# A change to a kernel

A Trainium2 kernel in raw Bass. Each change is traced through the code before it is run; then its result is given, and at the end why.

## The inputs

From the reference program:

~~~python
D_MODEL = 2048
BATCH = 1
SEQ = 256
DEPTH = 2
SSM_GROUP = 16
SSM_STATE = 64
SSM_GROUPS = D_MODEL // SSM_GROUP
HEAD_DIM = 128
N_HEADS = D_MODEL // HEAD_DIM
D_FF = 11 * D_MODEL // 4
CONV_WIDTH = 3
BLOCK_Q = 128
N_A_LAYERS = max(1, DEPTH // 2)
N_B_LAYERS = DEPTH - N_A_LAYERS
N_MOD = 6
NORM_EPS = 1e-6
STEP_MIN = 1e-3
STEP_MAX = 1e-1
FORGET_BIAS_MEAN = 3.0
kernel_name = "yoco_s5_fox_convffn_adaln"
~~~

The reference program's inputs, by name, type and shape:

~~~text
x: float32 [1, 256, 2048]
c: float32 [1, 2048]
mod_w: float32 [2, 2048, 12288]
mod_b: float32 [2, 12288]
norm_mix_g: float32 [2, 2048]
norm_ffn_g: float32 [2, 2048]
ssm_w_in: float32 [1, 2048, 2048]
ssm_log_step: float32 [1, 128]
ssm_a_re: float32 [1, 128, 64]
ssm_a_im: float32 [1, 128, 64]
ssm_b_re: float32 [1, 128, 64, 16]
ssm_b_im: float32 [1, 128, 64, 16]
ssm_c_re: float32 [1, 128, 16, 64]
ssm_c_im: float32 [1, 128, 16, 64]
ssm_d: float32 [1, 128, 16]
ssm_glu_w: float32 [1, 2048, 2048]
ssm_glu_b: float32 [1, 2048]
ssm_w_out: float32 [1, 2048, 2048]
kv_mod_w: float32 [2048, 4096]
kv_mod_b: float32 [4096]
kv_norm_g: float32 [2048]
kv_w: float32 [2048, 4112]
forget_b: float32 [16]
attn_w_q: float32 [1, 2048, 2048]
attn_w_out: float32 [1, 2048, 2048]
ffn_w_up: float32 [2, 2048, 11264]
ffn_conv_w: float32 [2, 3, 11264]
ffn_conv_b: float32 [2, 11264]
ffn_w_down: float32 [2, 5632, 2048]
final_norm_g: float32 [2048]
~~~

## The kernel

This version passes the check below. Parts that the changes do not touch are left out, as marked.

~~~python
from contextlib import ExitStack
import concourse.bass as bass
from concourse import mybir
F32 = mybir.dt.float32
F32R = mybir.dt.float32r
ALU = mybir.AluOpType
ACT = mybir.ActivationFunctionType
AX_X = mybir.AxisListType.X
P = 128
D = 2048
S = 256
KT = D // P
TB = S // P
FF = 11 * D // 4
FT = FF // P
HEADS = 16
GROUPS, STATE, GW = 128, 64, 16
# ... lines 18 to 21 left out
ROUND = 12582912.0
TWO_PI_1 = 6.28125
# ... lines 24 to 30 stand in the diff
GU = KT // UK
DU = FT // UK
SH_M0, SC_M0, G_M0, SH_F0, SC_F0, G_F0, SH_KV, SC_KV, SH_M1, SC_M1, G_M1, SH_F1, SC_F1, G_F1 = range(14)
U_IN = 0
U_GLU = U_IN + 2 * GU
U_OUT = U_GLU + 2 * GU
U_UP0 = U_OUT + 2 * GU
U_DOWN0 = U_UP0 + 11 * GU
U_K = U_DOWN0 + 2 * DU
U_V = U_K + 2 * GU
U_Q = U_V + 2 * GU
U_AO = U_Q + 2 * GU
U_UP1 = U_AO + 2 * GU
U_DOWN1 = U_UP1 + 11 * GU
U_END = U_DOWN1 + 2 * DU
XG = KT
XD0 = XG + 2 * GU + KT
XD1 = XD0 + 2 * DU + 3 * KT
# ... lines 49 to 59 stand in the diff
            emit(i * step, j)
def trunk(nc, x, c, mod_w, mod_b, norm_mix_g, norm_ffn_g, ssm_w_in, ssm_log_step, ssm_a_re, ssm_a_im,
# ... lines 62 to 65 left out
    with ctx:
        top = [16512]
        def sb(name, shape, dt=F32, at=None):
            n = 2 if dt == mybir.dt.bfloat16 else 4
            for d in shape[1:]:
                n *= d
            if at is None:
                at = top[0]
                top[0] += (n + 31) // 32 * 32
# ... lines 75 to 83 stand in the diff
        h = sb("h", [P, 2, KT, S], F32R)
        big_at = top[0]
        big = sb("big", [P, 3, KT, S])
        acc_at = top[0]
        mod_acc = sb("mod_acc", [P, D])
        ones = sb("ones", [P, P])
# ... lines 90 to 96 left out
        cT = sb("cT", [P, KT])
        half_pi = sb("half_pi", [P, 1])
        eps = sb("eps", [P, 1])
        scr_at = top[0]
# ... lines 101 to 103 left out
        def gain(n, kt=None):
            return gains[:, n * KT:(n + 1) * KT] if kt is None else gains[:, n * KT + kt:n * KT + kt + 1]
        u_t = big[:, 0]
# ... lines 107 to 109 left out
        ffg = sb("ffg", [P, 48, S], at=big_at)
# ... lines 111 to 122 left out
        prod = sb("prod", [P, 4, 2, S], at=scr_at)
        yb = sb("yb", [P, 2, S], at=scr_at + 8192)
# ... lines 125 to 130 stand in the diff
        fc = sb("fc", [P, 4, S], at=scr_at + 1536)
        fw_raw = sb("fw_raw", [P, KT, HEADS], at=scr_at + 5632)
# ... lines 133 to 135 left out
        att = sb("att", [P, 4, 384], at=scr_at + 5632)
        att_t = sb("att_t", [P, 2, 384], at=scr_at + 5632 + 6144)
# ... lines 138 to 144 stand in the diff
        x_loaded, nat_loaded, ab_loaded, bc_loaded, fw_loaded = (
            sem("x_loaded"), sem("nat_loaded"), sem("ab_loaded"), sem("bc_loaded"), sem("fw_loaded"))
        consts, silu_done, rest_loaded, b_loaded, c_loaded = (
            sem("consts"), sem("silu_done"), sem("rest_loaded"), sem("b_loaded"), sem("c_loaded"))
        prep_red, gs_done, fc_zero, iota_done, zhi_done, zlo_done, x_out, copied, f_act = (
            sem("prep_red"), sem("gs_done"), sem("fc_zero"), sem("iota_done"), sem("zhi_done"), sem("zlo_done"), sem("x_out"), sem("copied"), sem("f_act"))
        turned, turned_out = sem("turned"), sem("turned_out")
        prep_act, prep_dve, bar_done = sem("prep_act"), sem("prep_dve"), sem("bar_done")
# ... lines 153 to 159 stand in the diff
        s_sg, s_zg = sem("s_sg"), sem("s_zg")
        conv_act, conv_1, conv_2, silu_c, ffg_done = (
            sem("conv_act"), sem("conv_1"), sem("conv_2"), sem("silu_c"), sem("ffg_done"))
        fw_split, f_sum, f_evac, f_turn, f_step, f_cum, sel_done, mask_done = (
            sem(n) for n in ("fw_split", "f_sum", "f_evac", "f_turn", "f_step", "f_cum", "sel_done", "mask_done"))
        a_s, a_masked, a_max, a_neg, a_exp, a_rec, a_p, a_t, a_tc, a_o, a_ohi, a_olo = (
            sem(f"a_{n}") for n in ("s", "masked", "max", "neg", "exp", "rec", "p", "t", "tc", "o", "ohi", "olo"))
        o_scaled, o_turned, o_copied, stored = sem("o_scaled"), sem("o_turned"), sem("o_copied"), sem("stored")
        block = ctx.enter_context(nc.Block())
        def rows(w):
            return w.rearrange("(t p) n -> p t n", p=P)
        w_in_v, glu_v, w_out_v = rows(ssm_w_in[0]), rows(ssm_glu_w[0]), rows(ssm_w_out[0])
# ... lines 172 to 174 left out
        mod_v = [rows(mod_w[0]), rows(kv_mod_w), rows(mod_w[1])]
        def mod_section(s):
            return (0, s) if s < SH_KV else (1, s - SH_KV) if s < SH_M1 else (2, s - SH_M1)
# ... lines 178 to 191 stand in the diff
            def load_pair(wv, col, base, s=None):
                for g in range(2):
                    def one(k, j):
                        load_w(lambda r: wv[:, bass.ds(k * UK + (j * UK + r), 1), col + UC * g:col + UC * (g + 1)], base + GU * g + j, k)
                        if s is not None:
                            load_m(s, GU * g + j, k)
# ... lines 198 to 204 left out
            def load_down(layer, base, sections=None):
                for g in range(2):
                    def one(k, j, m):
                        load_w(lambda r: down_v[layer][:, bass.ds(k * UK + (j * UK + r), 1), UC * g:UC * (g + 1)], base + DU * g + j, k)
                        if m:
                            load_m(sections[g], j, k)
# ... lines 211 to 233 stand in the diff
                load_up(0, i + 1, U_UP0 + 16, i * 16, s=(SH_KV, i))
            with sp.Fori(0, 2) as i:
# ... lines 236 to 251 left out
        N_BATCH = 30
        @block.gpsimd
        def _(pool):
# ... lines 255 to 287 left out
            pool.wait_ge(turned_out, N_BATCH)
            s5(0)
            with pool.Fori(1, 8) as m:
                s5(m)
            def gate(g, base):
                pool.wait_ge(silu_c, g + (base + 1))
                pool.tensor_tensor(ffg[:, bass.ds(g * 4, 4)], conv[:, 0:4], conv[:, 4:8], ALU.mult).then_inc(ffg_done, 1)
            with pool.Fori(0, 11) as g:
                gate(g, 0)
            pool.wait_ge(ffg_done, 11)
            pool.memset(fc[:, :, :], 0.0).then_inc(fc_zero, 1)
# ... lines 299 to 312 left out
        def _(act):
# ... lines 314 to 366 left out
                    turn_out(B_CT + 4 * n + b, c_t[:, n, 4 * b:4 * b + 4].rearrange("p t s -> p (t s)"), scale=(1.0, -1.0)[n])
            for n in range(2):
# ... lines 369 to 382 stand in the diff
                act.wait_ge(mod_ready, shift + 1)
                def one(k, j):
                    act.wait_ge(scaled, k + (KT * n + j + 1))
# ... lines 386 to 399 stand in the diff
                def f(g):
                    act.wait_ge(w_used, base + GU * (g + 1))
                    src = psum[:, 4 * g:4 * g + 4]
                    if len(dst(g).shape) == 4:
# ... lines 404 to 413 stand in the diff
                ge(act, s_prod, m * 8 + 2 * (q - 1))
                act.wait_ge(s_r, m * 4 + (q + 1))
# ... lines 416 to 420 left out
            def s5(m):
# ... lines 422 to 424 left out
                act.activation(u_t[:, bass.ds(m * 2, 2)], yb[:, :], ACT.Gelu_apprx_tanh).then_inc(s_g, 1)
            s5(0)
# ... lines 427 to 439 stand in the diff
                        t = 4 * b + j
                        act.activation(big[:, 1, 8 * g + t], psum[:, 4 * g + t // 2, S * (t % 2):S * (t % 2 + 1)], ACT.Sigmoid,
                                       bias=gain(GLUB, 8 * g + t)).then_inc(s_sg, 1)
                for b in range(2):
# ... lines 444 to 453 stand in the diff
                    act.wait_ge(w_used, g * GU + (up_base + GU))
                    for t in range(8):
                        tile = g * 4 + (t if t < 4 else t - 4 + FT)
                        a = act.activation(conv[:, t], psum[:, bank + t // 2, S * (t % 2):S * (t % 2 + 1)], ACT.Identity,
# ... lines 458 to 492 stand in the diff
            plain_pair(U_K, copy_out(U_K, 2, lambda g: big[:, 0, 8 * g:8 * g + 8].rearrange("p (b t) s -> p b (t s)", b=4)))
            plain_pair(U_V, copy_out(U_V, 4, lambda g: v_nat[:, :, UC * g:UC * g + UC].rearrange("p t (b n) -> p t b n", b=2)))
# ... lines 495 to 502 left out
            def heads(i):
# ... lines 504 to 509 left out
                for e in range(4):
                    act.wait_ge(a_t, i * 4 + (e + 1))
                    ge(act, a_o, i * 4 + (e - 1))
                    act.activation(att_t[:, e % 2], psum[:, 4 + e % 2, 0:384], ACT.Copy).then_inc(a_tc, 1)
# ... lines 514 to 516 left out
            def out_hi(i, e):
                act.wait_ge(a_o, i * 4 + (e + 1))
                act.activation(h[:, 0, bass.ds(i * 4 + e, 1)], psum[:, 6 + e % 2, 0:S].unsqueeze(1), ACT.Copy).then_inc(a_ohi, 1)
# ... lines 520 to 529 stand in the diff
        @block.vector
# ... lines 531 to 548 stand in the diff
                dve.tensor_tensor(modT[:, bass.ds(sdyn + s, 1)], psum[:, bank, 0:KT].unsqueeze(1),
# ... lines 550 to 567 stand in the diff
            mod_add(SH_M0, 1)
            RE, IM, DRE, DIM, MAG, TURN, SIN, COS, K1, K2, FR, FI = range(12)
            seen = [0]
            def pd(ins):
                ins.then_inc(prep_dve, 1)
# ... lines 573 to 623 left out
            for n, (a, b, op) in enumerate(((0, 1, ALU.subtract), (1, 0, ALU.add))):
                if n:
                    dve.wait_ge(bar_done, 4)
                dve.tensor_tensor(b_tmp[:, 0], b_raw[:, a], f_r, ALU.mult).then_inc(bar_done, 1)
                dve.tensor_tensor(b_tmp[:, 1], b_raw[:, b], f_i, ALU.mult).then_inc(bar_done, 1)
# ... lines 629 to 631 left out
                    dve.tensor_tensor(b_bar[r, n, :, g, :], b_tmp[r, 0], b_tmp[r, 1], op).then_inc(bar_done, 1)
                mod_add(SH_M0, 6 + n)
# ... lines 634 to 643 stand in the diff
                if sums is not None:
                    i, bank = sums
# ... lines 646 to 658 left out
                def scale_x(k, j):
                    dve.scalar_tensor_tensor(out=buf[:, bass.ds(k + j, 1)], in0=xT[:, bass.ds(k + j, 1)], scalar=gain_of(k + j),
                                             in1=rstd[:, :].unsqueeze(1), op0=ALU.mult, op1=ALU.mult).then_inc(scaled, 1)
                def rest(k, j):
                    dve.wait_ge(xhi_done, k + (XN[n] + j + 1))
                    dve.scalar_tensor_tensor(out=h[:, 1, bass.ds(k + j, 1)], in0=buf[:, bass.ds(k + j, 1)],
                                             scalar=modT[:, shift, bass.ds(k + j, 1)], in1=h[:, 0, bass.ds(k + j, 1)].bitcast(F32),
                                             op0=ALU.add, op1=ALU.subtract).then_inc(xlo_done, 1)
# ... lines 667 to 686 stand in the diff
                    dve.wait_ge(w_used, base + units * (g + 1))
                    dve.wait_ge(mod_ready, section + 1)
                    for t in range(8):
# ... lines 690 to 700 stand in the diff
                dve.wait_ge(s_v, m * 4 + (q + 1))
# ... lines 702 to 750 left out
            with dve.Fori(1, 8) as m:
                s5(m)
# ... lines 753 to 759 stand in the diff
                    dve.wait_ge(s_sg, t + 4)
                    dve.tensor_tensor(big[:, 1, t:t + 4], big[:, 1, t:t + 4], big[:, 0, t:t + 4], ALU.mult).then_inc(s_zg, 1)
                for b in range(2):
# ... lines 763 to 784 stand in the diff
                norm(n, sq, scale, shift, NF0 + layer, sums)
                def taps(g, bank):
                    for b in range(4):
                        dve.wait_ge(conv_act, g * 4 + (4 * gbase + b + 1))
                        for lag, tap, done in ((1, 1, conv_1), (2, 0, conv_2)):
                            if lag == 2:
                                dve.wait_ge(conv_1, g * 4 + (4 * gbase + b + 1))
                            for t in (2 * b, 2 * b + 1):
                                tile = g * 4 + (t if t < 4 else t - 4 + FT)
                                c0 = S * (t % 2)
                                ins = dve.scalar_tensor_tensor(
                                    out=conv[:, t, lag:], in0=psum[:, bank + b, c0:c0 + S - lag],
                                    scalar=convT[:, layer, tap, bass.ds(tile, 1)], in1=conv[:, t, lag:], op0=ALU.mult, op1=ALU.add)
# ... lines 798 to 836 stand in the diff
            pair(U_K, none, SC_F1)
            pair(U_V, none, G_F1)
            dve.wait_ge(f_sum, 1)
            dve.tensor_copy(f_nat[:, :, :], psum[:, 0, 0:TB * HEADS].rearrange("p (t n) -> p t n", t=TB)).then_inc(f_evac, 1)
            dve.wait_ge(f_turn, 1)
            dve.wait_ge(fc_zero, 1)
            dve.tensor_scalar(fc[0:HEADS, 0], psum[0:HEADS, 1, 0:S], fb[:, :], None, ALU.add).then_inc(f_step, 1)
# ... lines 844 to 855 left out
            def heads(i):
# ... lines 857 to 864 left out
                for e in range(4):
# ... lines 866 to 868 left out
                    for tb, (c0, c1) in enumerate(((0, P), (P, 3 * P))):
                        ins = dve.tensor_scalar(att[:, e, c0:c1], att[:, e, c0:c1], stat[:, 2, e, tb:tb + 1], None, ALU.mult)
                    ins.then_inc(a_p, 1)
                for e in range(4):
                    dve.wait_ge(a_ohi, i * 4 + (e + 1))
                    hd = bass.ds(i * 4 + e, 1)
                    dve.tensor_tensor(h[:, 1, hd], psum[:, 6 + e % 2, 0:S].unsqueeze(1), h[:, 0, hd].bitcast(F32),
                                      ALU.subtract).then_inc(a_olo, 1)
            dve.wait_ge(mask_done, 3)
            heads(0)
# ... lines 879 to 885 stand in the diff
            mm = lambda out, a, b, start=False: pe.matmul(out, a, b, start=start, stop=False, skip_group_check=True)
            def turn(b, blocks, ready=None):
                if ready is not None:
                    pe.wait_ge(*ready)
                ge(pe, turned_out, b - 7)
                c0 = 0
                for src in blocks:
                    n = src.shape[0]
                    ins = pe.transpose(psum[0:src.shape[1], b % 8, c0:c0 + n], src, ident[0:n, 0:n])
                    c0 += n
                ins.then_inc(turned, 1)
            def mod_sum(s, bank, sdyn=0):
                pe.wait_ge(mod_used, sdyn * KT + KT * (s + 1))
                for kt in range(KT):
                    ins = mm(psum[:, bank, kt:kt + 1], mod_acc[:, P * kt:P * (kt + 1)], ones[:, 0:1], kt == 0)
# ... lines 901 to 916 left out
                                            for i in range(4)], (bar_done, 4 * n + 4))
# ... lines 918 to 934 stand in the diff
                        c0 = k * UC + P * t
                        wh, wl = w_hi[:, sl, c0:c0 + P], w_lo[:, sl, c0:c0 + P]
                        acc = psum[:, bank + t // 2, S * (t % 2):S * (t % 2 + 1)]
                        mm(acc, wh, x_hi, first and k == 0 and t % 2 == 0)
# ... lines 939 to 964 stand in the diff
                b = 4 + 2 * (q % 2)
                ge(pe, s_rotm, m * 4 + (q - 1))
                n = m * 2 + q // 2
                for part in range(2):
                    for e in range(2):
                        r = slice(32 * (2 * (q % 2) + e), 32 * (2 * (q % 2) + e) + 32)
                        ins = mm(psum[:, b + e, S * part:S * (part + 1)], b_t[r, part, n], u_t[r, n], part == 0)
                ins.then_inc(s_bu, 1)
            def outputs(m, q):
# ... lines 974 to 976 left out
                for half in range(2):
                    pe.wait_ge(s_prod, m * 8 + (2 * q + half + 1))
                    for e in range(2):
                        r = slice(32 * (2 * (q % 2) + e), 32 * (2 * (q % 2) + e) + 32)
                        for i in range(2):
                            ins = mm(psum[r, q // 2, 0:S], c_t[:, half, n, r], prod[:, 2 * half + i, e],
                                     half == 0 and i == 0)
                    ins.then_inc(s_y, 1)
# ... lines 985 to 990 left out
            pe.wait_ge(copied, 2)
# ... lines 992 to 1009 stand in the diff
                        h_group(up_base + GU * g, 4 * g, dyn=p * 16)
                    if sections:
                        mod_sum(sections[0], 0, p)
# ... lines 1013 to 1030 stand in the diff
                        acc = [psum[:, bank + 2 * tb + e] for e in range(2)]
                        wh, wl = ([w[:, sl, k * UC + 512 * e:k * UC + 512 * (e + 1)] for e in range(2)] for w in (w_hi, w_lo))
# ... lines 1033 to 1036 left out
                        for e in range(2):
                            ins = mm(acc[e], x_lo, wh[e])
# ... lines 1039 to 1058 left out
            def heads(i):
# ... lines 1060 to 1077 left out
                def values(e):
# ... lines 1079 to 1082 left out
                    mm(psum[:, 6 + e % 2, P:S], v_h[1], att_t[:, e % 2, S:3 * P]).then_inc(a_o, 1)
# ... lines 1084 to 1088 left out
            pe.wait_ge(copied, 8)
            pe.wait_ge(sel_done, 2)
# ... lines 1091 to 1099 stand in the diff
                for j in range(4):
                    ins = pe.transpose(psum[:, b % 4, P * j:P * (j + 1)], big[:, 0, 4 * (b % 4) + j, P * (b // 4):P * (b // 4 + 1)],
                                       ident[:, :])
                ins.then_inc(o_turned, 1)
# ... lines 1104 to 1122 left out
~~~

## The check

Each version is built for the chip and then run in the instruction-level simulator with its race detector on. The run must end, and the outputs must be finite and agree with the reference within bounds. A version can fail by a data race, a semaphore race, a deadlock, NaN or inf, wrong values, a read of memory that it has not written, or a refusal by the build. The simulator fills memory that was never written with NaN and refuses most reads of bytes that still belong to an earlier tile. The race detector takes semaphore waits and drains, with what follows from them, as order. Queue order serves between TensorE's matmuls and transposes, except in the row-tile case below; on another engine it does not order a compute instruction's write after an earlier compute instruction's read, whatever the distance. It also counts as data races, when nothing orders them, two engines on one PSUM bank and 32-partition quadrant, reads included; two matmuls from different row tiles of one tiling mode into one bank and quadrant; and two Pool instructions in which different Q7 cores both read or both write the same 16 partitions, the cores being counted from each operand's start partition. A wait on an engine's compute instruction covers its earlier compute instructions. Most reads of SBUF or PSUM bytes last written under another tensor's name are refused, padding included.

## Change 1, to the kernel above

~~~diff
--- before.py
+++ after.py
@@ -24,7 +24,7 @@
 TWO_PI_2 = 0.0019340515136718750
 TWO_PI_3 = 2 * PI - TWO_PI_1 - TWO_PI_2
 MASKED = -1.0e30
-NRAW, NSPLIT, NMOD = 4, 2, 2
+NW, NMOD, LEAD = 4, 2, 3
 UK = 2
 UC = 1024
 WF = UK * UC
@@ -49,11 +49,15 @@
 XN = (0, XG + 2 * GU, XD0 + 2 * DU, XD0 + 2 * DU + KT, XD0 + 2 * DU + 2 * KT)
 BANK_DOWN = (0, 4)
 PREP_DVE = 22
+FIRST = 2 * KT
 def flat(ap):
     return ap.rearrange("p a n -> p (a n)")
 def ge(eng, sem, value):
     if not (isinstance(value, int) and value <= 0):
         eng.wait_ge(sem, value)
+def ring(slots, i):
+    t = (12 if slots == 2 else 0) + 2 * (i % slots)
+    return slice(t, t + 2)
 def steps(eng, n, step, emit):
     with eng.Fori(0, n // step) as i:
         for j in range(step):
@@ -75,9 +79,11 @@
             return nc.alloc_sbuf_tensor_at(name, shape, dt, offset=at)
         def sem(name):
             return ctx.enter_context(nc.semaphore(name))
-        w_raw = sb("w_raw", [P, NRAW, WF])
-        w_hi = sb("w_hi", [P, NSPLIT, WF], F32R)
-        w_lo = sb("w_lo", [P, NSPLIT, WF], F32R)
+        raw_at = top[0]
+        w_raw = sb("w_raw", [P, NW, WF])
+        w_lo = sb("w_lo", [P, NW, WF], F32R, at=raw_at)
+        w_hi = sb("w_hi", [P, NW, WF], F32R)
+        first = sb("first", [P, NW, 2, D], at=raw_at)
         m_raw = sb("m_raw", [P, NMOD, D])
         xT = sb("xT", [P, KT, S])
         h_at = top[0]
@@ -125,6 +131,7 @@
         arg = sb("arg", [P, 2, 2, S], at=scr_at + 10240)
         prm = sb("prm", [P, 4, ST], at=scr_at + 14336)
         iota = sb("iota", [P, S], at=scr_at + 15360)
+        sqb = sb("sqb", [P, 8, S], at=scr_at + 8192)
         conv = sb("conv", [P, 8, S], at=scr_at)
         sel = sb("sel", [P, HEADS, P], at=acc_at)
         mask = sb("mask", [P, 384], at=scr_at)
@@ -138,7 +145,7 @@
         stat = sb("stat", [P, 3, 4, TB], at=scr_at + 5632 + 6144 + 3072)
         fb = sb("fb", [HEADS, 1], at=scr_at + 5632 + 6144 + 3072 + 96)
         psum = ctx.enter_context(nc.psum_tensor("psum_all", [P, 8, 512], F32))
-        w_full = [sem(f"w_full{i}") for i in range(NRAW)]
+        w_full = [sem(f"w_full{i}") for i in range(NW)]
         m_full = [sem(f"m_full{i}") for i in range(NMOD)]
         hi_done, lo_done, w_used = sem("hi_done"), sem("lo_done"), sem("w_used")
         mod_used, acc_ready, sum_ready, mod_ready = sem("mod_used"), sem("acc_ready"), sem("sum_ready"), sem("mod_ready")
@@ -153,7 +160,8 @@
         c_zero = sem("c_zero")
         sq_done, ss_done, r_done, scaled, xhi_done, xlo_done = (
             sem("sq_done"), sem("ss_done"), sem("r_done"), sem("scaled"), sem("xhi_done"), sem("xlo_done"))
-        evac = sem("evac")
+        ss_half = sem("ss_half")
+        first_full = [sem(f"first_full{i}") for i in range(NW)]
         s_v, s_k, s_r, s_abs, s_tab, s_bu = (sem(n) for n in ("s_v", "s_k", "s_r", "s_abs", "s_tab", "s_bu"))
         s_rotm, s_rota, s_z, s_prod, s_y, s_yd, s_g = (
             sem(n) for n in ("s_rotm", "s_rota", "s_z", "s_prod", "s_y", "s_yd", "s_g"))
@@ -178,14 +186,16 @@
         @block.sync
         def _(sp):
             def load_w(src, st, dyn=0):
-                if st >= NRAW:
-                    sp.wait_ge(lo_done, dyn + (st - NRAW + 1))
+                if st < NW:
+                    sp.wait_ge(mod_used, FIRST - 2 * (NW - 1 - st // 2))
+                else:
+                    sp.wait_ge(w_used, dyn + (st - NW + 1))
                 for k in range(UK):
-                    sp.dma_start(w_raw[:, st % NRAW, UC * k:UC * (k + 1)], src(k)).then_inc(w_full[st % NRAW], 16)
+                    sp.dma_start(w_raw[:, st % NW, UC * k:UC * (k + 1)], src(k)).then_inc(w_full[st % NW], 16)
             def load_m(s, kt, dyn=0, sdyn=0):
                 t, ms = mod_section(s)
                 st = KT * s + kt
-                if st >= NMOD:
+                if not (isinstance(sdyn, int) and isinstance(dyn, int)) or st >= FIRST + NMOD:
                     sp.wait_ge(mod_used, sdyn * KT + dyn + (st - NMOD + 1))
                 src = mod_v[t][:, bass.ds(dyn + kt, 1), bass.ds(sdyn * D + ms * D, D)]
                 sp.dma_start(m_raw[:, st % NMOD], src).then_inc(m_full[st % NMOD], 16)
@@ -211,23 +221,23 @@
                     steps(sp, KT, 4, lambda k, j: one(k, j, sections is not None))
                     for j in range(KT, DU):
                         one(0, j, False)
-            for kt in range(NMOD):
-                load_m(SH_M0, kt)
-            steps(sp, KT - NMOD, 2, lambda k, j: load_m(SH_M0, NMOD + j, k))
-            steps(sp, KT, 2, lambda k, j: load_m(SC_M0, j, k))
+            for n in range(FIRST // 2):
+                s, kt = n // (KT // 2), 2 * n % KT
+                ge(sp, mod_used, 2 * (n - NW + 1))
+                sp.dma_start(first[:, n % NW],
+                             mod_v[0][:, kt:kt + 2, D * s:D * (s + 1)]).then_inc(first_full[n % NW], 16)
             for j in range(2 * GU):
                 k, g = j % GU, j // GU
                 load_w(lambda r: w_in_v[:, UK * k + r, UC * g:UC * g + UC], U_IN + j)
-            for j in range(NRAW):
+            for j in range(NW):
                 load_w(lambda r: glu_v[:, UK * j + r, 0:UC], U_GLU + j)
-            steps(sp, KT, 2, lambda k, j: load_m(G_M0, j, k))
-            for j in range(NRAW, GU):
-                load_w(lambda r: glu_v[:, UK * j + r, 0:UC], U_GLU + j)
-            def glu_half(k, j):
-                load_w(lambda r: glu_v[:, bass.ds(k * UK + (j * UK + r), 1), UC:2 * UC], U_GLU + GU + j, k)
-                for e in range(2):
-                    load_m(SH_F0, 2 * j + e, k * 2)
-            steps(sp, GU, 4, glu_half)
+            for j in range(NMOD):
+                load_m(G_M0, j)
+            steps(sp, KT - NMOD, 2, lambda k, j: load_m(G_M0, NMOD + j, k))
+            for j in range(2 * GU):
+                if j >= NW:
+                    load_w(lambda r: glu_v[:, UK * (j % GU) + r, UC * (j // GU):UC * (j // GU + 1)], U_GLU + j)
+                load_m(SH_F0, j)
             load_pair(w_out_v, 0, U_OUT, SC_F0)
             load_up(0, 0, U_UP0, 0, s=(G_F0, 0))
             with sp.Fori(0, 2) as i:
@@ -369,14 +379,17 @@
                 for b in range(4):
                     turn_out(B_BT + 4 * n + b, b_t[:, n, 4 * b:4 * b + 4].rearrange("p t s -> p (t s)"))
             def hi(st, dyn=0):
-                act.wait_ge(w_full[st % NRAW], dyn * (16 * UK // NRAW) + 16 * UK * (st // NRAW + 1))
-                ge(act, w_used, dyn + (st - NSPLIT + 1))
-                act.activation(w_hi[:, st % NSPLIT], w_raw[:, st % NRAW], ACT.Copy).then_inc(hi_done, 1)
-            def squares(buf, ready):
-                act.wait_ge(*ready)
+                act.wait_ge(w_full[st % NW], dyn * (16 * UK // NW) + 16 * UK * (st // NW + 1))
+                if st < NW:
+                    act.wait_ge(mod_used, FIRST - 2 * (1 - st // 2))
+                act.activation(w_hi[:, st % NW], w_raw[:, st % NW], ACT.Copy).then_inc(hi_done, 1)
+            def squares(i, g):
+                if g:
+                    act.wait_ge(ss_half, i)
                 for b in range(4):
-                    act.activation(buf[:, 4 * b:4 * b + 4], xT[:, 4 * b:4 * b + 4], ACT.Square).then_inc(sq_done, 1)
-            def root(i, bank=7):
+                    act.wait_ge(x_out, KT * (i - 1) + 8 * g + 2 * b + 2)
+                    act.activation(sqb[:, 2 * b:2 * b + 2], xT[:, 8 * g + 2 * b:8 * g + 2 * b + 2], ACT.Square).then_inc(sq_done, 1)
+            def root(i, bank):
                 act.wait_ge(ss_done, i + 1)
                 act.activation(rstd[:, :], psum[:, bank, 0:S], ACT.Sqrt, scale=1.0 / D, bias=eps[:, :]).then_inc(r_done, 1)
             def norm_hi(buf, shift, n):
@@ -386,14 +399,14 @@
                     act.activation(h[:, 0, bass.ds(k + j, 1)], buf[:, bass.ds(k + j, 1)], ACT.Identity,
                                    bias=modT[:, shift, bass.ds(k + j, 1)]).then_inc(xhi_done, 1)
                 steps(act, KT, 4, one)
-            def ring_hi(src, unit0, i, k=0, t0=None):
-                ge(act, w_used, k + (unit0 + i - 1))
+            def ring_hi(src, unit0, i, slots, k=0, t0=None):
+                ge(act, w_used, k + (unit0 + i - slots + 1))
                 t = 2 * i if t0 is None else t0
-                act.activation(h[:, 0, 12 + 2 * (i % 2):14 + 2 * (i % 2)], src[:, bass.ds(k * 2 + t, 2)], ACT.Copy).then_inc(xhi_done, 1)
+                act.activation(h[:, 0, ring(slots, i)], src[:, bass.ds(k * 2 + t, 2)], ACT.Copy).then_inc(xhi_done, 1)
             def plain_pair(base, evac_out=None):
                 for g in range(2):
                     for j in range(GU):
-                        hi(base + GU * g + j + 2)
+                        hi(base + GU * g + j + LEAD)
                     if evac_out is not None:
                         evac_out(g)
             def copy_out(base, count, dst, scale=1.0):
@@ -404,10 +417,12 @@
                         src = src.rearrange("p (t b) n -> p t b n", t=TB)
                     act.activation(dst(g), src, ACT.Copy, scale=scale).then_inc(copied, 1)
                 return f
-            squares(big[:, 0], (turned_out, N_BATCH))
-            hi(U_IN)
-            hi(U_IN + 1)
-            root(0)
+            act.wait_ge(turned_out, N_BATCH)
+            for b in range(8):
+                act.activation(big[:, 0, 2 * b:2 * b + 2], xT[:, 2 * b:2 * b + 2], ACT.Square).then_inc(sq_done, 1)
+            for j in range(LEAD):
+                hi(U_IN + j)
+            root(0, 7)
             norm_hi(big[:, 0], SH_M0, 0)
             plain_pair(U_IN, copy_out(U_IN, 0, lambda g: u_t[:, 8 * g:8 * g + 8].rearrange("p (b t) s -> p b (t s)", b=4)))
             def tables(m, q):
@@ -427,13 +442,13 @@
             with act.Fori(1, 8) as m:
                 s5(m)
             for i in range(2):
-                ring_hi(u_t, U_GLU, i)
+                ring_hi(u_t, U_GLU, i, 2)
             for g in range(2):
                 for j in range(GU):
                     i = GU * g + j + 2
-                    hi(U_GLU + i)
+                    hi(U_GLU + i + LEAD - 2)
                     if i < 2 * GU:
-                        ring_hi(u_t, U_GLU, i, t0=2 * (i % GU))
+                        ring_hi(u_t, U_GLU, i, 2, t0=2 * (i % GU))
                 act.wait_ge(w_used, U_GLU + GU * (g + 1))
                 for b in range(2):
                     for j in range(4):
@@ -444,10 +459,9 @@
                     act.wait_ge(s_zg, 2 * g + b + 1)
                     t = 8 * g + 4 * b
                     act.activation(h[:, 0, t:t + 4], big[:, 1, t:t + 4], ACT.Copy).then_inc(zhi_done, 1)
-            plain_pair(U_OUT)
-            def ffn(layer, n, buf, sq, shift, up_base, down_base, gbase, ready):
-                squares(sq, ready)
-                root(1 if n == 1 else 3)
+            plain_pair(U_OUT, lambda g: squares(1, g))
+            def ffn(layer, n, sq, shift, up_base, down_base, gbase, n_sum):
+                root(n_sum - 1, 3)
                 norm_hi(sq, shift, n)
                 def taps(g, bank):
                     ge(act, ffg_done, g + gbase)
@@ -458,35 +472,35 @@
                                            scale=convT[:, layer, 2, bass.ds(tile, 1)], bias=convT[:, layer, 3, bass.ds(tile, 1)])
                         if t % 2:
                             a.then_inc(conv_act, 1)
-                    act.wait_ge(conv_2, g * 4 + (4 * gbase + 4))
+                    act.wait_ge(conv_2, g * 4 + (4 * gbase + 2))
                     act.activation(conv[:, 0:4], conv[:, 0:4], ACT.Silu).then_inc(silu_c, 1)
                 with act.Fori(0, 5) as p:
                     for g in range(2):
                         for j in range(GU):
-                            hi(up_base + GU * g + j + 2, p * 16)
+                            hi(up_base + GU * g + j + LEAD, p * 16)
                         taps(p * 2 + g, 4 * g)
-                for j in range(GU):
-                    hi(up_base + 10 * GU + j + 2)
+                for j in range(GU - LEAD):
+                    hi(up_base + 10 * GU + j + LEAD)
+                act.wait_ge(ffg_done, gbase + 2)
+                for i in range(LEAD):
+                    hi(down_base + i)
+                    ring_hi(ffg, down_base, i, 4)
                 taps(10, 0)
                 act.wait_ge(ffg_done, gbase + 11)
-                for i in range(2):
-                    ring_hi(ffg, down_base, i)
+                def down(i, k=0):
+                    if down_base + i < U_END:
+                        hi(down_base + i, k)
+                    if i < 2 * DU:
+                        ring_hi(ffg, down_base, i, 4, k, t0=2 * (i % DU))
                 for g in range(2):
-                    def one(k, j):
-                        i = DU * g + 2 + j
-                        hi(down_base + i, k)
-                        ring_hi(ffg, down_base, i, k, t0=4 + 2 * j)
-                    steps(act, DU - 2, 4, one)
-                    for i in (DU * (g + 1), DU * (g + 1) + 1):
-                        if down_base + i < U_END:
-                            hi(down_base + i)
-                        if g == 0:
-                            ring_hi(ffg, down_base, i, t0=2 * (i - DU))
-            ffn(0, 1, None, big[:, 2], SH_F0, U_UP0, U_DOWN0, 0, (x_out, 2))
-            squares(big[:, 0], (x_out, 4))
+                    steps(act, 16, 4, lambda k, j: down(DU * g + LEAD + j, k))
+                    for j in range(16 + LEAD, DU + LEAD):
+                        down(DU * g + j)
+                    squares(n_sum, g)
+            ffn(0, 1, big[:, 2], SH_F0, U_UP0, U_DOWN0, 0, 2)
             act.dma_start(fw_raw[:, :, :], kv_v[:, :, 2 * D:2 * D + HEADS]).then_inc(fw_loaded, 16)
             act.dma_start(fb[:, :], forget_b.rearrange("(h a) -> h a", a=1)).then_inc(fw_loaded, 16)
-            root(2)
+            root(2, 7)
             norm_hi(big[:, 0], SH_KV, 2)
             act.wait_ge(fw_loaded, 32)
             act.activation(fw_hi[:, :, :], fw_raw[:, :, :], ACT.Copy).then_inc(fw_split, 1)
@@ -520,10 +534,9 @@
             heads(0)
             with act.Fori(1, 4) as i:
                 heads(i)
-            plain_pair(U_AO)
-            ffn(1, 4, None, big[:, 2], SH_F1, U_UP1, U_DOWN1, 11, (x_out, 6))
-            squares(big[:, 0], (x_out, 8))
-            root(4)
+            plain_pair(U_AO, lambda g: squares(3, g))
+            ffn(1, 4, big[:, 2], SH_F1, U_UP1, U_DOWN1, 11, 4)
+            root(4, 7)
             for b in range(8):
                 act.wait_ge(o_turned, b + 1)
                 act.activation(out_nat[:, b // 4, 512 * (b % 4):512 * (b % 4 + 1)], psum[:, b % 4, :], ACT.Copy).then_inc(o_copied, 1)
@@ -531,18 +544,23 @@
         def _(dve):
             def lo(st, dyn=0):
                 dve.wait_ge(hi_done, dyn + (st + 1))
-                ge(dve, w_used, dyn + (st - NSPLIT + 1))
-                dve.tensor_tensor(w_lo[:, st % NSPLIT], w_raw[:, st % NRAW], w_hi[:, st % NSPLIT].bitcast(F32),
+                dve.tensor_tensor(w_lo[:, st % NW], w_raw[:, st % NW], w_hi[:, st % NW].bitcast(F32),
                                   ALU.subtract).then_inc(lo_done, 1)
             def mod_add(s, kt, dyn=0, sdyn=0):
                 st = KT * s + kt
-                dve.wait_ge(m_full[st % NMOD], sdyn * 128 + dyn * 8 + 16 * (st // NMOD + 1))
+                if s < 2:
+                    n = st // 2
+                    dve.wait_ge(first_full[n % NW], dyn * 2 + 16 * (n // NW + 1))
+                    block = first[:, n % NW, kt % 2]
+                else:
+                    dve.wait_ge(m_full[st % NMOD], sdyn * 128 + dyn * 8 + 16 * ((st - FIRST) // NMOD + 1))
+                    block = m_raw[:, st % NMOD]
                 if isinstance(dyn, int) and kt == 0:
                     ge(dve, sum_ready, sdyn + s)
-                    dve.tensor_scalar(mod_acc[:, :], m_raw[:, 0], cT[:, 0:1], None, ALU.mult).then_inc(mod_used, 1)
+                    dve.tensor_scalar(mod_acc[:, :], block, cT[:, 0:1], None, ALU.mult).then_inc(mod_used, 1)
                     return
                 dve.wait_ge(mod_used, sdyn * KT + dyn + st)
-                dve.scalar_tensor_tensor(out=mod_acc[:, :], in0=m_raw[:, st % NMOD], scalar=cT[:, bass.ds(dyn + kt, 1)],
+                dve.scalar_tensor_tensor(out=mod_acc[:, :], in0=block, scalar=cT[:, bass.ds(dyn + kt, 1)],
                                          in1=mod_acc[:, :], op0=ALU.mult, op1=ALU.add).then_inc(mod_used, 1)
             def mod_out(s, bank, sdyn=0):
                 dve.wait_ge(sum_ready, sdyn + (s + 1))
@@ -550,18 +568,18 @@
                                   mod_bias[:, bass.ds(sdyn * KT + s * KT, KT)].unsqueeze(1), ALU.add).then_inc(mod_ready, 1)
             def pair(base, evac, s=None, dyn=0, sdyn=0):
                 if s is not None:
-                    mod_add(s, 0, 0, sdyn)
-                    mod_add(s, 1, 0, sdyn)
-                for j in range(2, 2 * GU):
+                    for j in range(LEAD):
+                        mod_add(s, j, 0, sdyn)
+                for j in range(LEAD, 2 * GU):
                     lo(base + j, dyn)
-                    if j == GU + 1:
+                    if j == GU + LEAD - 1:
                         evac(0)
                     if s is not None:
                         mod_add(s, j, 0, sdyn)
-                lo(base + 2 * GU, dyn)
+                for j in range(LEAD):
+                    lo(base + 2 * GU + j, dyn)
                 if s is not None:
                     mod_out(s, 0, sdyn)
-                lo(base + 2 * GU + 1, dyn)
                 evac(1)
             dve.wait_ge(turned_out, B_C + 1)
             mod_add(SH_M0, 0)
@@ -634,10 +652,10 @@
             dve.wait_ge(consts, 5)
             dve.tensor_tensor_scan(out=iota[:, :], data0=iota[:, :], data1=iota[:, :], initial=0.0, op0=ALU.mult,
                                    op1=ALU.add).then_inc(iota_done, 1)
-            steps(dve, KT // 2, 2, lambda k, j: mod_add(SH_M0, KT // 2 + j, k))
-            mod_add(SC_M0, 0)
-            mod_add(SC_M0, 1)
-            steps(dve, KT - 2, 2, lambda k, j: mod_add(SC_M0, 2 + j, k))
+            for kt in range(KT // 2, KT):
+                mod_add(SH_M0, kt)
+            for kt in range(KT):
+                mod_add(SC_M0, kt)
             mod_out(SH_M0, 0)
             mod_out(SC_M0, 1)
             def norm(n, buf, scale, shift, g, sums=None, free=None):
@@ -667,20 +685,19 @@
                 if scale is None:
                     steps(dve, KT, 4, scale_x)
                     return
-                for j in range(4):
+                for j in range(2):
                     scale_x(0, j)
-                with dve.Fori(0, 3) as i:
-                    for j in range(4):
-                        scale_x(i * 4, j + 4)
-                    for j in range(4):
-                        rest(i * 4, j)
-                for j in range(4):
-                    rest(12, j)
-            def ring_lo(src, i, count, unit0, k=0, t0=None):
+                with dve.Fori(0, KT // 2 - 1) as i:
+                    for j in range(2):
+                        scale_x(i * 2, j + 2)
+                    for j in range(2):
+                        rest(i * 2, j)
+                for j in range(2):
+                    rest(KT - 2, j)
+            def ring_lo(src, i, count, slots, k=0, t0=None):
                 dve.wait_ge(xhi_done, k + (count + i + 1))
-                ge(dve, w_used, k + (unit0 + i - 1))
                 t = 2 * i if t0 is None else t0
-                r = slice(12 + 2 * (i % 2), 14 + 2 * (i % 2))
+                r = ring(slots, i)
                 dve.tensor_tensor(h[:, 1, r], src[:, bass.ds(k * 2 + t, 2)], h[:, 0, r].bitcast(F32), ALU.subtract).then_inc(xlo_done, 1)
             def add_to_x(base, units, section, banks=(0, 4)):
                 def f(g):
@@ -690,11 +707,11 @@
                         ins = dve.scalar_tensor_tensor(out=xT[:, 8 * g + t], in0=psum[:, banks[g] + t // 2, S * (t % 2):S * (t % 2 + 1)],
                                                        scalar=modT[:, section, 8 * g + t:8 * g + t + 1], in1=xT[:, 8 * g + t],
                                                        op0=ALU.mult, op1=ALU.add)
-                    ins.then_inc(x_out, 1)
+                        ins.then_inc(x_out, 1)
                 return f
             none = lambda g: None
-            lo(U_IN)
-            lo(U_IN + 1)
+            for j in range(LEAD):
+                lo(U_IN + j)
             norm(0, big[:, 0], SC_M0, SH_M0, NM0, (0, 7))
             pair(U_IN, none)
             def round_arg(m, q):
@@ -753,7 +770,7 @@
             for i in range(2):
                 if i == 0:
                     dve.wait_ge(s_g, 8)
-                ring_lo(u_t, i, XG, U_GLU)
+                ring_lo(u_t, i, XG, 2)
             def sigmoid_gate(g):
                 for b in range(2):
                     t = 8 * g + 4 * b
@@ -763,22 +780,18 @@
                     t = 8 * g + 4 * b
                     dve.wait_ge(zhi_done, 2 * g + b + 1)
                     dve.tensor_tensor(h[:, 1, t:t + 4], big[:, 1, t:t + 4], h[:, 0, t:t + 4].bitcast(F32), ALU.subtract).then_inc(zlo_done, 1)
-            for j in range(2, GU + 2):
+            mod_out(G_M0, 4)
+            for j in range(LEAD):
+                mod_add(SH_F0, j)
+            for j in range(LEAD, 2 * GU + LEAD):
                 lo(U_GLU + j)
-                ring_lo(u_t, j, XG, U_GLU, t0=2 * (j % GU))
-                if j == GU:
-                    mod_out(G_M0, 0 + 4)
-            sigmoid_gate(0)
-            for j in range(GU + 2, 2 * GU):
-                for e in range(2):
-                    mod_add(SH_F0, 2 * (j - GU - 2) + e)
-                lo(U_GLU + j)
-                ring_lo(u_t, j, XG, U_GLU, t0=2 * (j % GU))
-            for e in range(4):
-                mod_add(SH_F0, 2 * (GU - 2) + e)
-            lo(U_OUT)
+                if j - 1 < 2 * GU:
+                    ring_lo(u_t, j - 1, XG, 2, t0=2 * ((j - 1) % GU))
+                if j == GU + LEAD - 1:
+                    sigmoid_gate(0)
+                if j < 2 * GU:
+                    mod_add(SH_F0, j)
             mod_out(SH_F0, 0)
-            lo(U_OUT + 1)
             sigmoid_gate(1)
             pair(U_OUT, add_to_x(U_OUT, GU, G_M0), SC_F0)
             def ffn(layer, n, sq, scale, shift, gate_s, sums, up_base, down_base, gbase, count, sections):
@@ -798,39 +811,36 @@
                             ins.then_inc(done, 1)
                 with dve.Fori(0, 5) as p:
                     pair(up_base, lambda g: taps(p * 2 + g, 4 * g), G_F0 if sections else None, p * 16, p)
-                for j in range(2, GU + 2):
+                for j in range(LEAD, GU):
                     lo(up_base + 10 * GU + j)
+                for i in range(LEAD):
+                    lo(down_base + i)
+                    ring_lo(ffg, i, count, 4)
                 taps(10, 0)
-                dve.wait_ge(ffg_done, gbase + 11)
-                for i in range(2):
-                    ring_lo(ffg, i, count, down_base)
                 out = add_to_x(down_base, DU, gate_s, (4, 0))
                 for g in range(2):
                     s = sections[g] if sections else None
-                    def one(k, j, with_m):
-                        i = DU * g + 2 + j
-                        lo(down_base + i, k)
-                        ring_lo(ffg, i, count, down_base, k, t0=4 + 2 * j)
-                        if with_m:
-                            mod_add(s, 2 + j, k)
+                    def down(i, k=0, block=None):
+                        if down_base + i < U_END:
+                            lo(down_base + i, k)
+                        if i < 2 * DU:
+                            ring_lo(ffg, i, count, 4, k, t0=2 * (i % DU))
+                        if block is not None:
+                            mod_add(s, block, k)
+                    if s is None:
+                        steps(dve, 16, 4, lambda k, j: down(DU * g + LEAD + j, k))
+                    else:
+                        for j in range(LEAD):
+                            mod_add(s, j)
+                        steps(dve, 12, 4, lambda k, j: down(DU * g + LEAD + j, k, LEAD + j))
+                        for j in range(12 + LEAD, 16 + LEAD):
+                            down(DU * g + j, 0, j if j < KT else None)
+                    for j in range(16 + LEAD, DU + LEAD):
+                        down(DU * g + j)
                     if s is not None:
-                        mod_add(s, 0)
-                        mod_add(s, 1)
-                        steps(dve, 12, 4, lambda k, j: one(k, j, True))
-                        for j in range(12, DU - 2):
-                            one(0, j, j < KT - 2)
-                    else:
-                        steps(dve, DU - 2, 4, lambda k, j: one(k, j, False))
-                    for e in range(2):
-                        i = DU * (g + 1) + e
-                        if e and s is not None:
-                            mod_out(s, BANK_DOWN[g])
-                        if down_base + i < U_END:
-                            lo(down_base + i)
-                        if g == 0:
-                            ring_lo(ffg, i, count, down_base, t0=2 * (i - DU))
+                        mod_out(s, BANK_DOWN[g])
                     out(g)
-            ffn(0, 1, big[:, 2], SC_F0, SH_F0, G_F0, (1, 7), U_UP0, U_DOWN0, 0, XD0, (G_M1, SH_F1))
+            ffn(0, 1, big[:, 2], SC_F0, SH_F0, G_F0, (1, 3), U_UP0, U_DOWN0, 0, XD0, (G_M1, SH_F1))
             norm(2, big[:, 0], SC_KV, SH_KV, NKV, (2, 7))
             dve.wait_ge(fw_split, 1)
             dve.tensor_tensor(fw_lo[:, :, :], fw_raw[:, :, :], fw_hi[:, :, :].bitcast(F32), ALU.subtract).then_inc(fw_split, 1)
@@ -879,7 +889,7 @@
             with dve.Fori(1, 4) as i:
                 heads(i)
             pair(U_AO, add_to_x(U_AO, GU, G_M1))
-            ffn(1, 4, big[:, 2], SC_F1, SH_F1, G_F1, (3, 7), U_UP1, U_DOWN1, 11, XD1, None)
+            ffn(1, 4, big[:, 2], SC_F1, SH_F1, G_F1, (3, 3), U_UP1, U_DOWN1, 11, XD1, None)
             norm(5, big[:, 0], None, None, NFIN, (4, 7))
         @block.tensor
         def _(pe):
@@ -918,17 +928,17 @@
             pe.wait_ge(turned_out, N_BATCH)
             mod_sum(SH_M0, 0)
             mod_sum(SC_M0, 1)
-            def sums(i, buf, bank):
-                for kt in range(KT):
-                    if kt % 4 == 0:
-                        pe.wait_ge(sq_done, 4 * i + kt // 4 + 1)
-                    ins = mm(psum[:, bank, 0:S], ones[:, :], buf[:, kt], kt == 0)
-                ins.then_inc(ss_done, 1)
+            def sums(i, g, buf, bank):
+                for kt in range(8):
+                    if kt % 2 == 0:
+                        pe.wait_ge(sq_done, 8 * i + 4 * g + kt // 2 + 1)
+                    ins = mm(psum[:, bank, 0:S], ones[:, :], buf[:, kt], g == 0 and kt == 0)
+                ins.then_inc(ss_done if g else ss_half, 1)
             def unit(st, dyn, bank, xt, x_ready, first=False):
                 pe.wait_ge(lo_done, dyn + (st + 1))
                 for sem_, value in x_ready:
                     pe.wait_ge(sem_, value)
-                sl = st % NSPLIT
+                sl = st % NW
                 for k in range(UK):
                     x_hi, x_lo = xt(k)
                     for t in range(8):
@@ -939,26 +949,32 @@
                         mm(acc, wh, x_lo)
                         ins = mm(acc, wl, x_hi)
                 ins.then_inc(w_used, 1)
-            def group(base, n, bank, xt, ready, dyn=0):
+            def group(base, n, bank, xt, ready, dyn=0, n_sum=None):
                 def one(k, j, first=False):
                     unit(base + j, dyn + k, bank, lambda r: xt(k, j, r), ready(k, j), first)
-                one(0, 0, True)
-                one(0, 1)
-                with pe.Fori(0, n // 2 - 1) as i:
-                    for j in range(2):
-                        one(i * 2, 2 + j)
-            def h_group(base, bank, dyn=0, made=None):
+                for j in range(NW):
+                    one(0, j, j == 0)
+                if n_sum is not None:
+                    sums(*n_sum)
+                if n >= 3 * NW:
+                    with pe.Fori(0, n // NW - 1) as i:
+                        for j in range(NW):
+                            one(i * NW, NW + j)
+                for j in range(n // NW * NW if n >= 3 * NW else NW, n):
+                    one(0, j)
+            def h_group(base, bank, dyn=0, made=None, n_sum=None):
                 group(base, GU, bank, lambda k, j, r: [flat(h[:, n, bass.ds(k * UK + (j * UK + r), 1)]) for n in range(2)],
-                      lambda k, j: [(made[0], k * UK + (made[1] + UK * (j + 1)))] if made else [], dyn)
-            def h_pair(base, made=None):
+                      lambda k, j: [(made[0], k * UK + (made[1] + UK * (j + 1)))] if made else [], dyn, n_sum)
+            def h_pair(base, made=None, n_sum=None):
                 h_group(base, 0, made=made)
-                h_group(base + GU, 4)
-            def ring_group(stage, first_unit, n, bank, count):
+                h_group(base + GU, 4, n_sum=n_sum)
+            def ring_group(stage, first_unit, n, bank, count, slots, n_sum=None):
                 def tiles(k, j, r):
-                    t = 12 + 2 * ((first_unit + j) % 2) + r
+                    t = ring(slots, first_unit + j).start + r
                     return h[:, 0, t], h[:, 1, t]
-                group(stage + first_unit, n, bank, tiles, lambda k, j: [(xlo_done, k + (count + first_unit + j + 1))])
-            sums(0, big[:, 0], 7)
+                group(stage + first_unit, n, bank, tiles, lambda k, j: [(xlo_done, k + (count + first_unit + j + 1))], n_sum=n_sum)
+            for g in range(2):
+                sums(0, g, big[:, 0, 8 * g:8 * g + 8], 7)
             pe.wait_ge(mod_ready, 2)
             h_pair(U_IN, (xlo_done, XN[0]))
             def inputs(m, q):
@@ -992,18 +1008,18 @@
             for m in range(8):
                 s5(m)
             pe.wait_ge(s_yd, 16)
-            ring_group(U_GLU, 0, GU, 0, XG)
             mod_sum(G_M0, 4)
+            ring_group(U_GLU, 0, GU, 0, XG, 2)
             pe.wait_ge(mod_ready, G_M0 + 1)
-            ring_group(U_GLU, GU, GU, 4, XG)
+            ring_group(U_GLU, GU, GU, 4, XG, 2)
             mod_sum(SH_F0, 0)
             pe.wait_ge(mod_ready, SH_F0 + 1)
             pe.wait_ge(zlo_done, 4)
-            h_pair(U_OUT)
+            h_pair(U_OUT, n_sum=(1, 0, sqb, 3))
             mod_sum(SC_F0, 0)
             pe.wait_ge(mod_ready, SC_F0 + 1)
-            def ffn(i, sq, up_base, down_base, x0, count, sections):
-                sums(i, sq, 7)
+            sums(1, 1, sqb, 3)
+            def ffn(n_sum, up_base, down_base, x0, count, sections):
                 pe.wait_ge(xlo_done, x0 + KT)
                 with pe.Fori(0, 5) as p:
                     for g in range(2):
@@ -1013,18 +1029,18 @@
                         pe.wait_ge(mod_ready, p + (sections[0] + 1))
                 h_group(up_base + 10 * GU, 0)
                 for g in range(2):
-                    ring_group(down_base, DU * g, DU, 4 * (1 - g), count)
+                    ring_group(down_base, DU * g, DU, 4 * (1 - g), count, 4, (n_sum, 0, sqb, 7) if g else None)
                     if sections:
                         mod_sum(sections[1 + g], BANK_DOWN[g])
                         pe.wait_ge(mod_ready, sections[1 + g] + 1)
-            ffn(1, big[:, 2], U_UP0, U_DOWN0, XN[1], XD0, (G_F0, G_M1, SH_F1))
-            sums(2, big[:, 0], 7)
+                sums(n_sum, 1, sqb, 7)
+            ffn(2, U_UP0, U_DOWN0, XN[1], XD0, (G_F0, G_M1, SH_F1))
             h_pair(U_K, (xlo_done, XN[2]))
             mod_sum(SC_F1, 0)
             pe.wait_ge(mod_ready, SC_F1 + 1)
             def v_unit(st, bank, kt, first=False):
                 pe.wait_ge(lo_done, st + 1)
-                sl = st % NSPLIT
+                sl = st % NW
                 for k in range(UK):
                     for tb in range(TB):
                         x_hi, x_lo = (h[:, n, kt + k, P * tb:P * (tb + 1)] for n in range(2))
@@ -1091,9 +1107,9 @@
             pe.wait_ge(f_cum, 1)
             for i in range(4):
                 heads(i)
-            h_pair(U_AO, (a_olo, 0))
-            ffn(3, big[:, 2], U_UP1, U_DOWN1, XN[4], XD1, None)
-            sums(4, big[:, 0], 7)
+            h_pair(U_AO, (a_olo, 0), (3, 0, sqb, 3))
+            sums(3, 1, sqb, 3)
+            ffn(4, U_UP1, U_DOWN1, XN[4], XD1, None)
             pe.wait_ge(scaled, 6 * KT)
             for b in range(8):
                 ge(pe, o_copied, b - 3)
~~~

### Trace

1. Hunks in order.
 - Constants: NRAW/NSPLIT become NW=4, with LEAD=3, FIRST=32 and `ring()`.
 - SBUF: `w_lo` lies on `w_raw`, `first` lies over `w_raw` and `w_hi`, and `sqb` is at scr_at+8192.
 - Semaphores: `evac` is removed; `ss_half` and `first_full` are added.
 - Sync: `load_w` waits on `w_used`; SH_M0 and SC_M0 load in pairs into `first`; the order of the GLU, G_M0 and SH_F0 loads changes.
 - Scalar: `hi`, `squares` in halves, `ring_hi` with slots, GLU, `ffn` with its `conv_2` threshold lowered, and the down loops.
 - Vector: `lo`, `mod_add`, `pair`, `norm`, `ring_lo`, `x_out` per tile, GLU, down.
 - Tensor: `sums` in halves on banks 3 and 7, `group` by fours, `ring_group`, `mod_sum(G_M0, 4)` earlier.

2. Space. Before: 4·8192 + 2·8192 + 2·8192 = 65536 bytes. After: 32768 for `w_raw`/`w_lo` and 32768 for `w_hi`. `first` is 4·2·2048·4 = 65536, exactly both. `sqb` covers scratch bytes 8192 to 16384 and ends where `iota` ends (15360+1024). There is no growth.

3. Does `first` get overwritten early? Its slot 0 covers w_raw slots 0 and 1 and last holds n=12, blocks 24 and 25. `load_w` for st 0,1 waits for mod_used 32−2·3 = 26; st 2,3 wait for 28. `hi` for st 0,1 waits for 30 (n=14, blocks 28 and 29); st 2,3 wait for 32. The `FIRST - 2 * (...)` waits cover each slot's last reader.

4. Weight ring. Load st waits for w_used ≥ st−3, so unit st−4 has been used. `hi` waits for the load, so its slot of `w_hi` is free too. `lo` reads `w_raw` and writes `w_lo` in place, element on element, and TensorE reads it under the name `w_lo`. The next write comes by DMA under `w_raw` and is read as `w_raw`. w_full per slot rises 32 per use, and `dyn * 8` matches 32/4. This is consistent.

5. `mod_add` counts. For s ≥ 2, `(st - FIRST) // NMOD + 1` starts at 1 for block 32. `load_m` has no wait for blocks 32 and 33, whose slots are new. From block 34 it waits for st−1. The `sdyn * 128` step is 16 blocks over 2 slots at 16 each.

6. GLU order for deadlock. Loads run SH_F0 blocks 0 to 3, then unit 4, block 4, and so on. VectorE does `lo(U_GLU+3)` on an already loaded slot, then ring part 2, then block 3. Unit 4's load itself waits only for unit 0, which needs `lo` 0 and ring part 0. At j=15 block 15 is added. In the U_OUT loads, unit 2 precedes block 2, while `lo(U_OUT+2)` comes before `mod_add(SC_F0, 0)`; block 1 there waits for mod_used 64, met at j=15. No cycle is seen.

7. Bank 3 in `sums(1, 0, sqb, 3)`: its first matmul waits for sq_done 9, the square of tiles 0 and 1. Can VectorE still be reading bank 3 for tiles 6 and 7? The sums follow unit U_OUT+11, which waits for `lo(U_OUT+11)`. VectorE runs `evac(0)` at j = GU+LEAD−1 = 10, before that `lo`, and a wait on an engine's compute instruction covers its earlier compute instructions. For down, sums follow unit 25, whose `lo` follows `out(0)`. Both close on `lo_done`.

8. `squares(i, 1)` waits for `ss_half` ≥ i, but norm 0 already made it 1, so for i=1 the wait does not cover `sums(1, 0)`. Is `sqb` overwritten under the reader? Squares of g=1 also wait for x_out beyond 8. VectorE gives that after w_used of the whole second group, and that group's last units follow the sums on TensorE. The `x_out` wait closes it although `ss_half` is one too low.

9. Down ring with four slots uses h tiles 0 to 7 while up group 10 still reads h. Part 0 waits for w_used ≥ down_base−3; tiles 0,1 belong to unit down_base−8, already used. Parts 0 to 2 read ffg tiles 0 to 5; ffg_done ≥ gbase+2 means 8 tiles. Closed by `ge(act, w_used, ...)` and the `ffg_done` wait.

10. The lowered wait in `taps`: `act.wait_ge(conv_2, g * 4 + (4 * gbase + 2))`, formerly +4. VectorE increments conv_2 once per bank b, after tiles 2b and 2b+1. For g=0, gbase=0 the value 2 means tiles 0 to 3 are final. The Silu works on `conv[:, 0:4]`, so its own operand is covered.

11. Who else relied on +4? GpSimd's gate is not in the diff: `pool.wait_ge(silu_c, g + (base + 1))`, then `pool.tensor_tensor(ffg[...], conv[:, 0:4], conv[:, 4:8], ALU.mult)`. Tiles 4 to 7 are completed by VectorE at b=2 and b=3 (`out=conv[:, t, lag:]`, lags 1 and 2). silu_c=1 now implies only conv_2 ≥ 2, while the b=2 and b=3 steps may still be running. ScalarE has already supplied conv_act 4 before the Silu, but that orders only its own Identity writes. No other wait stands in `gate`.

12. Could another semaphore order it? In group 0, `gate(0, 0)` waits for silu_c ≥ 1 alone; the loop variable adds nothing about conv_2. The first gate thus reads conv[:, 4:8] unordered with eight VectorE read-modify-writes of those tiles (four tiles, two lags). By the cycle costs in the Trainium skill's pages on VectorE and ScalarE, the Silu over 1024 elements takes about a microsecond, while the eight PSUM-sourced steps take longer, so a real overlap is likely as well. The same holds in every later group.

13. A second place: after `ffn(0, ...)` ScalarE issues `act.dma_start(fb[:, :], ...)`. `fb` is at scratch byte 5632+6144+3072+96 = 14944, inside `sqb[:, 6]` (14336 to 15360). `squares(2, 1)` has just written that tile, and `sums(2, 1)` reads it; `root(2, 7)`, which waits for ss_done, comes after the DMA is issued. Nothing orders this write with the square or with TensorE's read on partitions 0 to 15. It is another data race, met later, at the end of the first FFN's down projection.

14. Weighing: the aliased weight ring, halved sums and four-slot ring are ordered. The first fault met is the gate's read of conv[:, 4:8] against VectorE's taps in group 0 of the first FFN, unordered on every schedule; the `fb` load over `sqb` follows. Wrong values could also result, but the race detector should report the unordered access first. The forecast is a data race.

Verdict before the run: it fails with a data race (chance of passing: 3 in 100).

### Result

The version failed with a data race.

~~~text
RaceCondition: Single-core race (core 0)
READ(conv_92) without proper synchronization with prior op WRITE(conv_92) which is DVE instruction #674, but this READ is only synchronized with DVE instructions through #673.
Prior Instruction I-6542 : DVE TensorScalarPtr out=[dt.float32@conv_92_set+1025:[[2048, 128], [1, 255]]] in=[dt.float32@psum_all_set+1024:[[4096, 128], [1, 255]], dt.float32@convT_63_set:R[DVE_tmp_6547][[704, 128], [1, 1]], dt.float32@conv_92_set+1025:[[2048, 128], [1, 255]]] op0=AluOpType.mult reverse0=False op1=AluOpType.add reverse1=False apply_transpose=False is_tensor_scalar_addr=False is_scalar_tensor_tensor=True is_tensor_tensor_scan=False negate_second_output=False 
Current Instruction I-3172 :  PL TensorTensor out=[dt.float32@ffg_73_set:R[Pool_tmp_3179][[12288, 128], [1, 1024]]] in=[dt.float32@conv_92_set:[[2048, 128], [1, 1024]], dt.float32@conv_92_set+1024:[[2048, 128], [1, 1024]]] op=AluOpType.mult  update:S[ffg_done]++1
~~~

## Trying a fix

Steps 11 and 12 found it: the Pool read of `conv` is the gate, DVE #674 is the lag-1 step on tile 4 (bank 2), and #673 ends at conv_2 = 2. The gate needs conv_2's fourth count. Step 13's `fb` load is moved behind `root(2, 7)`.

~~~diff
--- before.py
+++ after.py
@@ -302,4 +302,5 @@
             def gate(g, base):
                 pool.wait_ge(silu_c, g + (base + 1))
+                pool.wait_ge(conv_2, g * 4 + (4 * base + 4))
                 pool.tensor_tensor(ffg[:, bass.ds(g * 4, 4)], conv[:, 0:4], conv[:, 4:8], ALU.mult).then_inc(ffg_done, 1)
             with pool.Fori(0, 11) as g:
@@ -500,6 +501,6 @@
             ffn(0, 1, big[:, 2], SH_F0, U_UP0, U_DOWN0, 0, 2)
             act.dma_start(fw_raw[:, :, :], kv_v[:, :, 2 * D:2 * D + HEADS]).then_inc(fw_loaded, 16)
+            root(2, 7)
             act.dma_start(fb[:, :], forget_b.rearrange("(h a) -> h a", a=1)).then_inc(fw_loaded, 16)
-            root(2, 7)
             norm_hi(big[:, 0], SH_KV, 2)
             act.wait_ge(fw_loaded, 32)
~~~

The gate now waits for all four `conv_2` counts of its group, while the Silu keeps its early start. The next group's counts need `ffg_done`, so they follow this wait. `root(2, 7)` waits for `ss_done` 3, which puts the `fb` load after the squares and their sums; `fw_loaded` still reaches 32. No space changes. The main risk is a left-out line that relies on the old `x_out` counts or scratch layout. Chance of passing: 80 in 100.

The patched version passed the check.

The run confirms the patched version as a whole, which was not run on a chip. The gate's wait cures the fault: four counts cover tiles 4 to 7, and Silu keeps its lowered threshold. The `fb` move was not tested alone. The `ss_half` threshold that step 8 calls one too low stays, covered by `x_out`.

## Why change 1 failed

A wait on `silu_c` covers Silu and ScalarE's earlier compute instructions, but of VectorE's work only what ScalarE had waited for by then. With `+ 4`, that included VectorE's work on tiles 4 to 7, and this implication protected the unchanged gate in the passing kernel. The rule comes from the check's message and from the Trainium skill's overview: engines synchronize only through semaphores. A chip could give wrong values: the gate can multiply by values still lacking one or both taps (not run).

The trace in hindsight. The forecast of a data race was right. Steps 10 to 12 decided it: the lowered threshold suits Silu's operand but not the gate's second one. Step 12's "every later group" rests, for the second layer, on a left-out call of `gate`, and so does the count that the added wait uses there.

Step 13's second fault recounts: `fb` at scratch byte 14944 lies in `sqb[:, 6]`, 14336 to 15360. No message shows it, since the run stopped earlier. The pass agrees with the closures in steps 3 to 9.

To carry over. When a change lowers a semaphore threshold because one instruction needs less, list everything that relied on the old wait: later instructions on the same engine, and every other engine that waits, directly or through other engines, on a semaphore raised by that instruction or a later one there. Check what each one reads and writes against the lower value.
